# A change to a kernel

A Trainium2 kernel in raw Bass. Each change is traced through the code before it is run; then its result is given, and at the end why.

## The inputs

From the reference program:

~~~python
D_MODEL = 1024
BATCH = 1
SEQ = 256
DEPTH = 1
SSD_INNER = 2 * D_MODEL
SSD_HEAD_DIM = 64
SSD_HEADS = SSD_INNER // SSD_HEAD_DIM
SSD_GROUPS = 8
SSD_HEADS_PER_GROUP = SSD_HEADS // SSD_GROUPS
SSD_STATE = 128
SSD_CONV = 4
SSD_CHUNK = 128
SSD_CONV_DIM = SSD_INNER + 2 * SSD_GROUPS * SSD_STATE
SC_WIDTH = D_MODEL
SC_KERNEL = 3
N_EXPERTS = 64
TOP_K = 8
N_EXPERT_GROUPS = 8
TOPK_EXPERT_GROUPS = 4
D_EXPERT = 256
ROUTED_SCALE = 2.5
MOE_BLOCK = 128
LN_EPS = 1e-5
RMS_EPS = 1e-5
ALPHA = (2.0 * DEPTH) ** 0.25
BETA = (8.0 * DEPTH) ** -0.25
_IN_SIZES = (SSD_INNER, SSD_CONV_DIM, SSD_HEADS, SC_WIDTH, SC_WIDTH, SC_WIDTH, D_MODEL, D_MODEL)
IN_COLS = int(sum(_IN_SIZES))
IN_SPLITS = [int(v) for v in np.cumsum(_IN_SIZES)[:-1]]
DEPTH_2 = 2
HEAD_DIM = 64
FOX_HEADS = 8
FOX_WIDTH = FOX_HEADS * HEAD_DIM
POOL_GROUPS = 4
POOL_WINDOWS = (2, 4, 8, 16)
POOL_WIDTH = D_MODEL - FOX_WIDTH
POOL_GROUP_DIM = POOL_WIDTH // POOL_GROUPS
Q_BLOCK = 128
DECAY_LORA = 64
def setup_inputs(seed=0):
    out = dict(first_inputs(seed))
    for name, value in second_inputs(seed + 1).items():
        if name != "x":
            out[name + "_2"] = value
    return out
def setup_inputs(seed=0):
    import zlib
    import numpy as np
    out = dict(_drawn_inputs(seed))
    spreads = {}
    factors = {'ssd_conv_b': 8.0,
     'ssd_D': 7.569,
     'ssd_norm_w': 2.861,
     'hy_q_gain_2': 4.024,
     'hy_k_gain_2': 4.089,
     'rw_k_k_2': 6.462,
     'rw_ln_b_2': 6.932}
    for name, (base, spread) in spreads.items():
        noise = np.random.default_rng([zlib.crc32(name.encode()), seed]).standard_normal(out[name].shape)
        drawn = base * np.exp(spread * noise) if base else spread * noise
        out[name] = __import__('jax').numpy.asarray(drawn.astype(out[name].dtype))
    for name, factor in factors.items():
        out[name] = (out[name] * factor).astype(out[name].dtype)
    return out
~~~

## The kernel

This version passes the check below. Parts that the changes do not touch are left out, as marked.

~~~python
from contextlib import ExitStack
import concourse.bass as bass
from concourse import mybir
F32 = mybir.dt.float32
F32R = mybir.dt.float32r
I32 = mybir.dt.int32
ALU = mybir.AluOpType
ACT = mybir.ActivationFunctionType
AX_X = mybir.AxisListType.X
P = 128
T = 256
NT = T // P
D = 1024
KC = D // P
INNER = 2 * D
HEADS = 32
GROUPS = 8
HPG = HEADS // GROUPS
HD = 64
# ... lines 20 to 30 left out
CH = 64
# ... lines 32 to 35 left out
EXP_M_HALF = 0.6065306597126334
SLOTS = 6
TW = 2048
BANKS = 8
R_BUFS = (3, 14)
TILE_STAGES = [("ada1", 8), ("z", 8), ("xbc", 16), ("sc", 12), ("gates", 8), ("sc_out", 4), ("gate1a", 2), ("gate1b", 2),
               ("ssd_out", 8),
               ("w_o", 4), ("ada2", 8), ("gate2", 4), ("moe", 3), ("hy_in", 10), ("hy_out", 4),
               ("ffn0", 3 * (D_FF // F_E)), ("rw_r", 4), ("rw_k", 4), ("rw_v", 4), ("rw_o", 4),
               ("ffn1", 3 * (D_FF // F_E))]
UNIT_STAGES = [("ada1", 8), ("h1T", 4), ("z", 8), ("dt", 3), ("xbc", 32), ("sc", 24), ("gates", 16), ("xsT", 8),
# ... lines 47 to 54 stand in the diff
    for name, n in stages:
        out[name] = at
        at += n
    out["end"] = at
    return out
def gate_up_tile(e, half):
    return (3 * e - 1 if e else 0) + half
def down_tile(e, last=False):
    return 3 * e + (2 if last else 4)
TILES = starts(TILE_STAGES)
UNITS = starts(UNIT_STAGES)
N_TILES = TILES["end"]
EXPERTS_BEFORE = {"moe": 0, "ffn0": 1, "ffn1": 1 + D_FF // F_E}
EXPERTS_OF = {"moe": 1, "ffn0": D_FF // F_E, "ffn1": D_FF // F_E}
SPLIT = ("z", "xbc", "sc", "gates", "ssd_out", "sc_out", "w_o", "moe", "hy_in", "hy_out", "ffn0", "rw_r", "rw_k", "rw_v", "rw_o", "ffn1")
ADA_ROWS = {"ada1": 0, "gate1a": 8, "gate1b": 10, "ada2": 12, "gate2": 20}
NEXT = {"ffn0": "rw_r"}
# ... lines 72 to 108 left out
def mu(kind, i, n=0):
# ... lines 110 to 165 left out
def rk(kind, q, i=0):
# ... lines 167 to 176 left out
def build(nc, a, out, dbg=None):
    with ExitStack() as ctx:
# ... lines 179 to 182 left out
        arena = ctx.enter_context(nc.sbuf_tensor("arena", [P, 16 * TW], F32))
# ... lines 184 to 187 left out
        small = ctx.enter_context(nc.sbuf_tensor("small", [P, 520], F32))
# ... lines 189 to 192 left out
        spare = ctx.enter_context(nc.sbuf_tensor("spare", [P, 2, TW], F32))
# ... lines 194 to 196 left out
        def sem(name):
            if name not in sems:
                sems[name] = ctx.enter_context(nc.semaphore(name))
            return sems[name]
        def buf(i, n=1):
            return arena[:, i * TW:(i + n) * TW]
        def rbuf(i, n=1):
            return arena_r[:, (i - R_BUFS[0]) * TW:(i - R_BUFS[0] + n) * TW]
        def tok(ap):
            return ap.rearrange("p (t n) -> p t n", t=NT)
        def feat(ap):
            return ap.rearrange("p (c t) -> p c t", t=T)
        def const(name, n=P):
            return cst[:, CONST[name]:CONST[name] + n]
        def heads(ap, w=HD):
            return ap.rearrange("p (h d) -> p h d", d=w)
        def spread(ap, n):
            return ap.unsqueeze(2).to_broadcast([ap.shape[0], ap.shape[1], n])
        def rows(ap, n):
            return ap.unsqueeze(1).to_broadcast([ap.shape[0], n, ap.shape[1]])
        small_at = starts([("c", 8), ("st", 24), ("mv", 4), ("ms", 2), ("sq", 32), ("rs", 32), ("dt", 64), ("dA", 64),
                           ("dec", 64), ("G", 2 * (EXPERTS + 1)), ("p2", 84), ("one", 1), ("warm", 1)])
        def sml(name, n, off=0):
            at = small_at[name] + off
            return small[:, at:at + n]
# ... lines 222 to 232 left out
        def pb(stage, i):
            return ps[:, bank(stage, i), :]
        def claim(pe, stage, i):
            if use(stage, i):
                pe.wait_ge(sem(f"ps_read{bank(stage, i)}"), use(stage, i))
        def filled(mm, stage, i):
            mm.then_inc(sem(f"ps_full{bank(stage, i)}"), 1)
        def full(eng, stage, i):
            eng.wait_ge(sem(f"ps_full{bank(stage, i)}"), use(stage, i) + 1)
        def read(ins, stage, i):
            ins.then_inc(sem(f"ps_read{bank(stage, i)}"), 1)
        def was_read(eng, stage, i):
            eng.wait_ge(sem(f"ps_read{bank(stage, i)}"), use(stage, i) + 1)
        def modulated(eng, stage, half):
            was_read(eng, stage, 4 * half + 3)
        def all_read(eng, stage, n):
            for i in range(max(0, n - BANKS), n):
                was_read(eng, stage, i)
        def units_in_bank(n, b):
            return (n - b + BANKS - 1) // BANKS
        def slot(stage, i):
            return (TILES[stage] + i) % SLOTS
        def loaded(pe, stage, i, rounds=0):
            pe.wait_ge(sem(f"w_loaded{slot(stage, i)}"), ((TILES[stage] + i) // SLOTS + 1 + rounds) * 16)
        def used(mm, stage, i):
            mm.then_inc(sem(f"w_used{slot(stage, i)}"), 1)
        def splits(stage, i, rounds=0):
# ... lines 260 to 274 left out
            def read(self, ins, stage, i):
                ins.then_inc(sem(f"ps_read{bank(stage, i)}"), 1)
                self.eng.wait_ge(sem(f"ps_read{bank(stage, i)}"), use(stage, i) + 1)
        for s in range(SLOTS):
            sem(f"w_loaded{s}")
            sem(f"w_used{s}")
# ... lines 281 to 285 left out
        hT = feat(buf(4))
# ... lines 287 to 289 left out
        stacked = buf(1)[:, D + 512:D + 512 + T]
# ... lines 291 to 296 left out
        b14, b15 = buf(14), buf(15)
# ... lines 298 to 318 left out
        rt_scores, biased, picked, gsel, part_no, unit = (pairs_of(b14[:, 128 * i:128 * (i + 1)]) for i in range(6))
# ... lines 320 to 367 left out
        hidT_hi, hidT_lo = (rbuf(5)[:, o:o + 512].rearrange("p (t n) -> p t n", t=NT) for o in (1024, 1536))
        hT_hi, hT_lo = feat(rbuf(4)), feat(rbuf(13))
        y_hi, y_lo = feat(rbuf(9, 2)), feat(rbuf(7, 2))
        scv_hi, scv_lo = feat(rbuf(5)), feat(rbuf(11))
        h1_lo = feat(rbuf(3))
        w_hi = [rbuf(i) for i in (9, 10, 11, 12, 7, 8)]
        high3 = [high[:, 0, :], high[:, 1, :], twin_r[:, :]]
        def hi_of(stage, i):
            return w_hi[slot(stage, i)] if stage in ("ffn0", "ffn1") else high3[(TILES[stage] + i) % 3]
        q_tok, k_tok = tok(buf(5)[:, 0:D]), tok(buf(5)[:, D:2 * D])
        v_tok, og = tok(buf(6)[:, 0:D]), tok(buf(6)[:, D:2 * D])
        u_tok = tok(buf(7)[:, 0:D])
        fgate = buf(8, 2)[:, 0:3 * D].rearrange("p (h n) -> p h n", n=3 * P)
        att_tok = tok(buf(9)[:, D:2 * D])
        qT, kTm = feat(buf(10)[:, 0:D]), feat(buf(10)[:, D:2 * D])
        att_l = buf(7)[:, D:2 * D].rearrange("p (s t n) -> p s t n", s=2, t=NT)
        att_p, att_pT = (buf(11)[:, 768 * i:768 * (i + 1)].rearrange("p (s n) -> p s n", s=2) for i in range(2))
        pooledT, catT = feat(buf(12)[:, 0:D]), feat(buf(13))
# ... lines 386 to 406 stand in the diff
        chunk_s = [ap.rearrange("p (h n) -> p h n", n=HD)
                   for ap in (buf(1)[:, D:D + 512], buf(1)[:, D + 512:2 * D], buf(8)[:, 0:512])]
        v_mean = sml("dt", 32)
        def by64(c):
            return slice(CH * c, CH * c + CH)
        def quad(q):
            return q // 2, range(4 * (q % 2), 4 * (q % 2) + 4), slice(512 * (q % 2), 512 * (q % 2) + 512)
        def p2(name, n, off=0):
            return sml("p2", n, P2[name] + off)
# ... lines 416 to 420 left out
        def _(sp):
            def tile(n):
                if n >= SLOTS:
                    sp.wait_ge(sem(f"w_used{n % SLOTS}"), n // SLOTS)
                sp.dma_start(ring[:, n % SLOTS, :], a["weights"][n]).then_inc(sem(f"w_loaded{n % SLOTS}"), 16)
# ... lines 426 to 442 left out
            if dbg:
                for i, (name, ap) in enumerate(dbg):
                    src = {"arena": arena[:], "small": small[:]}[name]
                    sp.dma_start(ap, src).then_inc(sem("dbg"), 16)
                    sp.wait_ge(sem("dbg"), 16 * (i + 1))
        @block.gpsimd
        def _(pool):
            def row(dst, src):
                return pool.dma_start(dst, src.to_broadcast([P, src.shape[1]]))
# ... lines 452 to 457 left out
            pool.dma_start(b15[:, 616:1128], a["router_w"]).then_inc(sem("params1_in"), 16)
            row(rows1, a["rows1"]).then_inc(sem("params1_in"), 16)
            pool.dma_start(sml("p2", 84), a["p2_params"]).then_inc(sem("params1_in"), 16)
# ... lines 461 to 506 left out
            row(buf(7), a["ln1"]).then_inc(sem("ln_in"), 16)
# ... lines 508 to 522 left out
            for s in (3, 4, 5):
                pool.wait_ge(sem(f"w_used{s}"), (TILES["hy_in"] - 1 - s) // SLOTS + 1)
# ... lines 525 to 557 left out
            row(buf(0), a["ln2"]).then_inc(sem("ln_in"), 16)
            pool.wait_ge(sem("combined"), STEPS)
            pool.dma_start(b15[:, 768:1024], a["f_w"]).then_inc(sem("hy_params_in"), 16)
            row(b15[:, 64:200], a["rows2"]).then_inc(sem("hy_params_in"), 16)
            pool.dma_start(b15[:, 256:768], a["pool_w"]).then_inc(sem("hy_params_in"), 16)
            pool.dma_start(b14, a["bands"]).then_inc(sem("hy_params_in"), 16)
            all_read(pool, "hy_out", 4)
            pool.dma_start(buf(0, 2)[:, 0:KC * 288], a["lora1"]).then_inc(sem("lora_in"), 16)
            pool.dma_start(buf(1)[:, 512:512 + D], a["lora2"]).then_inc(sem("lora_in"), 16)
# ... lines 567 to 577 stand in the diff
            clear(0)
            clear(1)
            full(pool, "rk", rk("n", 3, 0))
            full(pool, "rk", rk("n", 3, 1))
            row(buf(12), a["rw_ln"]).then_inc(sem("rw_ln_in"), 16)
            clear(2)
            clear(3)
            pool.wait_ge(sem("rw_ln_in"), 16)
            pool.wait_ge(sem("bonus"), 1)
            all_read(pool, "g2", 4)
            pool_step(pool.tensor_tensor(heads(buf(11)), heads(buf(10)), spread(sml("dec", 32), HD), ALU.mult))
            pool_step(pool.tensor_tensor(heads(buf(11)), heads(buf(11)), spread(v_mean, HD), ALU.add))
            pool_step(pool.tensor_tensor(tok(buf(11)), tok(buf(11)), rows(buf(12)[:, D:2 * D], NT), ALU.add))
            pool_step(pool.tensor_tensor(tok(buf(11)), tok(buf(11)), g_tok, ALU.mult))
            pool_step(pool.tensor_tensor(g_tok, g_tok, rows(buf(12)[:, 0:D], NT), ALU.mult), "y_parts")
# ... lines 593 to 595 left out
        def _(pe):
            late = []
            def carry(mm):
                if late:
                    mm.then_inc(sem(late.pop(0)), 1)
                return mm
            def used_late(stage, i):
                late.append(f"w_used{slot(stage, i)}")
            def split(stage, i, rounds=0):
                pe.wait_ge(sem(f"w_split{slot(stage, i)}"), splits(stage, i, rounds))
# ... lines 606 to 611 left out
            def product_tok(stage, lhs, unit, tile, ready=None):
                for t in range(NT):
                    claim(pe, stage, unit + t)
                for half in range(2):
                    if ready:
                        ready(half)
                    split(stage, tile + half)
                    for t in range(NT):
                        for k in range(4 * half, 4 * half + 4):
                            head, mm = three(pb(stage, unit + t), [part[:, k, tokens(t)] for part in lhs], stage,
                                             tile + half, slice((k % 4) * 512, (k % 4 + 1) * 512),
                                             k == 0, k == KC - 1)
                            if k == 4 * half and t == 0:
                                carry(head)
                        if half:
                            filled(mm, stage, unit + t)
                    if not half:
                        used(mm, stage, tile)
                used_late(stage, tile + 1)
# ... lines 631 to 650 left out
            def small_product(stage, unit, dst, pairs):
                claim(pe, stage, unit)
                for n, (lhs, rhs) in enumerate(pairs):
                    mm = pe.matmul(dst, lhs, rhs, start=(n == 0), stop=(n == len(pairs) - 1))
                    if n == 0 and len(pairs) > 1:
                        carry(mm)
                filled(mm, stage, unit)
# ... lines 658 to 695 left out
            def tokens(t):
                return slice(t * P, (t + 1) * P)
            def experts(stage):
# ... lines 699 to 741 left out
                def step(e, j, rounds=0, first=False, second=False):
                    warm = not first or before > 0
                    gate_up(e, j, rounds, 0, warm)
                    if not first:
                        turn_hidden(e - 1, 1, warm)
                        down(e - 1, down_tile(j - 1), rounds, 0, second, False)
                    gate_up(e, j, rounds, 1, warm)
                    turn_hidden(e, 0, warm)
                    if not first:
                        down(e - 1, down_tile(j - 1), rounds, 1, second, False)
# ... lines 752 to 775 left out
            def count_tokens():
# ... lines 777 to 784 left out
                for t in range(NT):
                    mm = pe.matmul(count_col, picked[:, t, :], ones[:, 0:1], start=(t == 0), stop=(t == NT - 1),
                                   skip_group_check=True)
                mm.then_inc(sem("slots"), 1)
            def rank_experts(k):
                if k == 2:
                    pe.wait_ge(sem("marks"), 2)
                    pe.matmul(rank_sums, ones[0:EXPERTS, :], ranked, start=True, stop=True,
                              skip_group_check=True).then_inc(sem("slots"), 1)
                if k == 4:
                    pe.wait_ge(sem("marks"), 3)
                    pe.matmul(upto_col, le[0:EXPERTS, 0:EXPERTS], extra, start=True, stop=True,
                              skip_group_check=True).then_inc(sem("slots"), 1)
                if k == 7:
# ... lines 799 to 801 left out
                    pe.matmul(owner_sums, ones[0:EXPERTS, :], owned, start=True, stop=True,
                              skip_group_check=True).then_inc(sem("slots"), 1)
            def routed():
# ... lines 805 to 861 left out
                def slot_table(dst, mark):
                    for q in range(16):
                        mm = pe.matmul(dst, token_mark[:, q, :], mark[:, q, :], start=(q == 0), stop=(q == 15),
                                       skip_group_check=True)
# ... lines 866 to 886 left out
            def partial(stage, u):
                claim(pe, stage, 2 * u)
                dst = pb(stage, 2 * u)
                for k in range(KC):
# ... lines 891 to 898 left out
                    if k == 3:
                        used(mm, stage, 2 * u)
                        for half in range(2):
                            r = ADA_ROWS[stage] + 2 * u + half
                            pe.matmul(dst[32 * half:32 * half + 32, 256 * half:256 * half + 256],
                                      ident[0:24, r:r + 1].to_broadcast([24, 32]), ada_bias, start=False, stop=False,
                                      skip_group_check=True)
# ... lines 906 to 924 left out
            def four_chunks(stage):
                def ready(half):
                    was_read(pe, stage, 2 * half)
                    was_read(pe, stage, 2 * half + 1)
# ... lines 929 to 956 left out
            for q in range(16):
# ... lines 958 to 967 left out
                filled(pe.matmul(pb("ssd", 4 * q + 2)[:, 0:256], ident, y_part[:, q % 2, :], start=False, stop=True,
                                 skip_group_check=True), "ssd", 4 * q + 2)
# ... lines 970 to 991 left out
            for j in range(8):
                split("ssd_out", j)
                feat_sum("ssd_out", j, j, (y_hi, y_lo), lambda k: slice(k * P, (k + 1) * P),
                         ready=None if j else lambda k: was_read(pe, "yT", k // 2))
# ... lines 996 to 1027 left out
            for i in range(4):
                src = (q_tok, k_tok)[i // 2]
# ... lines 1030 to 1067 left out
            all_read(pe, "pool", 4)
            for g in range(4):
                small_product("mix", g, pb("mix", g)[:, 0:T], [(pool_w[:, g, :], pooledT[:, g, :])])
# ... lines 1071 to 1073 left out
            all_read(pe, "attT", 2)
            for u in range(2):
                product_tok("hy_out", (hT_hi, hT_lo), 2 * u, 2 * u)
            pe.wait_ge(sem("scaled"), 7)
            turn_tile("f0T", 0)
            pe.wait_ge(sem("f0_ready"), 1)
            turn_tile("f0T", 1)
            all_read(pe, "f0T", 4)
            experts("ffn0")
            pe.wait_ge(sem("acc_read"), 4)
            pe.wait_ge(sem("scaled"), 8)
# ... lines 1085 to 1127 stand in the diff
            pe.wait_ge(sem("rw_tilde"), 3)
# ... lines 1129 to 1134 stand in the diff
            tiles_of = ((0, 0), (1, 1), (0, 1), (1, 0))
            def unit(kind, q, i=0):
                claim(pe, "rk", rk(kind, q, i))
                return pb("rk", rk(kind, q, i))
            def products(q):
                t, pairs, _ = quad(q)
                for ii in range(2):
                    dst = [unit("ab", q, 2 * ii + j) for j in range(2)]
                    for i in range(2):
                        for n, side in enumerate((kTf, bTf)):
                            p, cols = pairs[2 * ii + i], slice((2 * i + n) * P, (2 * i + n + 1) * P)
                            for j, c in tiles_of:
# ... lines 1147 to 1149 left out
                                if i == n == 1 and j != c:
                                    filled(mm, "rk", rk("ab", q, 2 * ii + j))
# ... lines 1152 to 1225 left out
            def chain(c):
                t, at = c // 2, by64(c % 2)
                dst = unit("s", c)
                for h in range(RW_H):
                    p, j, cols = h // 2, h % 2, slice(h * HD, (h + 1) * HD)
                    out = dst[by64(j), p * HD:(p + 1) * HD]
                    pe.matmul(out, b_hat[at, t, cols], u_rw[at, t, cols], start=(p == 0), stop=False,
                              skip_group_check=True)
                    mm = pe.matmul(out, k_hat[at, t, cols], v_rw[at, t, cols], start=False, stop=(c == 0),
                                   skip_group_check=True)
# ... lines 1236 to 1307 left out
        def _(act):
# ... lines 1309 to 1312 left out
            def copy_units(stage, n, dst, func=ACT.Copy):
                for i in range(n):
                    full(act, stage, i)
                    step.read(fn(dst(i), pb(stage, i), func), stage, i)
# ... lines 1317 to 1323 left out
            def round_tile(stage, i, rounds=0, turn=False):
                loaded(act, stage, i, rounds)
                s = slot(stage, i)
                if turn or (stage not in ("ffn0", "ffn1", "moe") and i >= 3):
                    act.wait_ge(sem(f"w_used{slot(stage, i - 3)}"), (TILES[stage] + i - 3) // SLOTS + 1)
                fn(hi_of(stage, i), ring[:, s, :], ACT.Copy).then_inc(sem(f"w_hi{s}"), 1)
            def round_ahead(stage, u, n):
                for i in ((0, 1, 2) if u < 0 else (2 * u + 3, 2 * u + 4)):
                    if i < n:
                        round_tile(stage, i)
# ... lines 1334 to 1336 left out
            def hT_parts(stage, gain=None):
                for i in range(4):
                    full(act, stage, i)
                    if gain is None:
                        fn(rbuf(4)[:, i * 512:(i + 1) * 512], pb(stage, i), ACT.Copy).then_inc(sem("hT_hi"), 1)
# ... lines 1342 to 1348 left out
            def root(n, off=0):
                roots[0] += 1
                act.wait_ge(sem("root_asked"), roots[0])
                step(fn(sml("rs", n, off), sml("sq", n, off), ACT.Sqrt), "root_done")
            scales = [0]
            def centred_rows(t):
                scales[0] += 1
                act.wait_ge(sem("scale_ready"), scales[0])
                fn(x[:, t, :], x[:, t, :], ACT.Identity, bias=sml("ms", 1, t),
                   scale=sml("rs", 1, t)).then_inc(sem("scaled"), 1)
# ... lines 1359 to 1366 left out
            def warm(func):
                step(fn(sml("warm", 1), sml("one", 1), func))
            def experts(stage):
# ... lines 1370 to 1373 left out
                def hidden(e, t, warm=True):
# ... lines 1375 to 1377 left out
                    fn(hidT_hi[:, t, :], ps[:, 6 + t, 0:T], ACT.Copy).then_inc(sem(f"hidT_hi{t}"), 1)
# ... lines 1379 to 1405 left out
            def routed():
# ... lines 1407 to 1412 left out
                def y_rounded(i):
                    if i >= 2:
                        act.wait_ge(sem("combined"), i - 1)
                    for n in range(2):
                        full(act, "moe", mu("y", i, n))
                        fn(y_high[:, i % 2, n * 512:(n + 1) * 512], pb("moe", mu("y", i, n)),
                           ACT.Copy).then_inc(sem("y_high"), 1)
# ... lines 1420 to 1508 left out
            for q in range(16):
# ... lines 1510 to 1518 left out
                if q == 13:
                    was_read(act, "ssd", 4 * (GROUPS - 1) + 2)
                    fn(rbuf(5), buf(11), ACT.Copy).then_inc(sem("scv_hi"), 1)
# ... lines 1522 to 1539 left out
            for j in range(8):
                act.wait_ge(sem("merged"), j + 1)
                fn(hT_hi[:, j, :], ga[:, j, :], ACT.Copy).then_inc(sem("hi_w_o"), 1)
# ... lines 1543 to 1586 left out
            for i in range(10):
# ... lines 1588 to 1597 left out
                if i == 8:
                    act.wait_ge(sem(f"w_used{slot('hy_in', 7)}"), (TILES["hy_in"] + 7) // SLOTS + 1)
                    round_tile("hy_out", 0)
                    act.wait_ge(sem(f"w_used{slot('hy_in', 8)}"), (TILES["hy_in"] + 8) // SLOTS + 1)
# ... lines 1602 to 1630 left out
            fn(rbuf(4)[:, D:2 * D], buf(13)[:, D:2 * D], ACT.Copy).then_inc(sem("hi_catT"), 1)
            for i in range(2):
                full(act, "attT", i)
                fn(rbuf(4)[:, i * 512:(i + 1) * 512], pb("attT", i), ACT.Copy).then_inc(sem("hi_catT"), 1)
            round_tiles("hy_out", 2, 3)
            round_tiles("ffn0", 0, 1)
            root(1, 0)
            scaled_rows()
            root(1, 1)
            hT_parts("f0T", p2("ffn_norm", 8))
            experts("ffn0")
            root(1, 0)
            scaled_rows()
            root(1, 1)
            round_tile("rw_r", 2)
            scaled_feat("r0T", hT, p2("mix_norm", 8, 8))
            def round_variant(n):
# ... lines 1648 to 1693 stand in the diff
                full(act, "artT", i)
# ... lines 1695 to 1700 stand in the diff
                t, _, cols = quad(q)
                for dst, kind in ((u_rw, "z"), (yv, "y0")):
                    full(act, "rk", rk(kind, q))
                    copy_unit(dst[:, t, cols], kind, q)
            def level(q, lv):
                if lv < 5:
                    full(act, "rk", rk(f"x{lv}", q, 1 if 1 <= lv <= 3 else 0))
                    copy_unit(nq[:, q, :, :].rearrange("p h n -> p (h n)"), f"n{lv}", q)
                if lv == 0:
                    read(fn(mq[q][:, :, 1, :], heads(pb("rk", rk("x0", q))), ACT.Copy), "rk", rk("x0", q))
            def solved(q):
                t, _, cols = quad(q)
                for dst, kind in ((a_til, "at"), (u_rw, "u")):
# ... lines 1714 to 1752 left out
        def _(dve):
            step = Steps(dve, "dve_order")
            ts, tt, stt = dve.tensor_scalar, dve.tensor_tensor, dve.scalar_tensor_tensor
            M, A, S = ALU.mult, ALU.add, ALU.subtract
            roots = [0]
            def inverse_root(n, off=0):
                roots[0] += 1
                dve.wait_ge(sem("root_done"), roots[0])
                step(dve.reciprocal(sml("rs", n, off), sml("rs", n, off)))
# ... lines 1762 to 1825 left out
            def rest_of_tile(stage, i, rounds=0):
                s = slot(stage, i)
                dve.wait_ge(sem(f"w_hi{s}"), splits(stage, i, rounds))
                tt(ring_lo[:, s, :], ring[:, s, :], hi_of(stage, i).bitcast(F32), S).then_inc(sem(f"w_split{s}"), 1)
            def rest_ahead(stage, u, n):
                for i in ((0, 1, 2) if u < 0 else (2 * u + 3, 2 * u + 4)):
                    if i < n:
                        rest_of_tile(stage, i)
# ... lines 1834 to 1911 left out
            def experts(stage):
# ... lines 1913 to 1917 left out
                def hidden(e, t):
                    dve.wait_ge(sem(f"hidT_hi{t}"), before + e + 1)
                    tt(hidT_lo[:, t, :], ps[:, 6 + t, 0:T], hidT_hi[:, t, :].bitcast(F32), S).then_inc(sem(f"hidT{t}"), 1)
# ... lines 1921 to 1949 left out
            step(dve.tensor_copy(c_cols, spread(sml("sq", 8), 32)), "c_cols")
# ... lines 1951 to 2214 left out
            step(dve.tensor_reduce(sml("sq", 32), heads(buf(12)), AX_X, A))
# ... lines 2216 to 2224 left out
            def row_max(h):
# ... lines 2226 to 2228 left out
                src = pb("att", 3 * h)[:, 0:3 * P].rearrange("p (b n) -> p b n", n=P)
# ... lines 2230 to 2256 left out
            rest_of_tiles("ffn0", 0, 1)
# ... lines 2258 to 2268 left out
            def ffn(stage):
                experts(stage)
                for i in range(4):
                    cols, t = slice(i % 2 * 512, i % 2 * 512 + 512), i // 2
# ... lines 2273 to 2279 left out
                        if i == 1:
                            ask_rms(0)
            ffn("ffn0")
            rms_of_second("r0_ready")
            rest_of_tile("rw_r", 2)
            def shift(half):
                c = slice(4 * half, 4 * half + 4)
# ... lines 2287 to 2357 stand in the diff
            step(tt(v_mean, v_mean, sml("dec", 32), M), "bonus")
            eye = const("eye", CH)
            def tile_heads(ap, t):
                return heads(tok(ap)[:, t, :])
            def tile_squares(t):
                step(tt(tile_heads(b15, t), tile_heads(b14, t), tile_heads(b14, t), M))
            def tile_spread(t):
                step(dve.tensor_reduce(sml("sq", 16, 16 * t), tile_heads(b15, t), AX_X, A))
                step(ts(sml("sq", 16, 16 * t), sml("sq", 16, 16 * t), 1.0 / HD, GN_EPS, M, A), "root_asked")
            def tile_out(t, first, count, name=None):
                at = slice(first * HD, (first + count) * HD)
                y = yv[:, t, at]
                step(tt(heads(y), heads(y), spread(sml("rs", count, 16 * t + first), HD), M))
                step(tt(y, y, g_tok[:, t, at], M))
                step(tt(y, y, tok(buf(11))[:, t, at], A), name)
# ... lines 2373 to 2382 left out
            def level(q, lv):
                if lv == 0:
                    full(dve, "rk", rk("x0", q))
                    tt(mq[q][:, :, 2, :], mq[q][:, :, 2, :], rows(eye, 8), A).then_inc(sem("rk_x"), 1)
# ... lines 2387 to 2473 left out
def _consts(np):
# ... lines 2475 to 2485 left out
    row, col = j % CH, np.arange(CH)[None, :]
# ... lines 2487 to 2502 left out
    at = [0]
# ... lines 2504 to 2615 left out
~~~

## The check

Each version is built for the chip and then run in the instruction-level simulator with its race detector on. The run must end, and the outputs must be finite and agree with the reference within bounds. A version can fail by a data race, a semaphore race, a deadlock, NaN or inf, wrong values, a read of memory that it has not written, or a refusal by the build. The simulator fills memory that was never written with NaN and refuses most reads of bytes that still belong to an earlier tile. The race detector takes semaphore waits and drains, with what follows from them, as order. Queue order serves between TensorE's matmuls and transposes, except in the row-tile case below; on another engine it does not order a compute instruction's write after an earlier compute instruction's read, whatever the distance. It also counts as data races, when nothing orders them, two engines on one PSUM bank and 32-partition quadrant, reads included; two matmuls from different row tiles of one tiling mode into one bank and quadrant; and two Pool instructions in which different Q7 cores both read or both write the same 16 partitions, the cores being counted from each operand's start partition. A wait on an engine's compute instruction covers its earlier compute instructions. Most reads of SBUF or PSUM bytes last written under another tensor's name are refused, padding included.

## Change 1, to the kernel above

~~~diff
--- before.py
+++ after.py
@@ -47,8 +47,8 @@
                ("BT", 2), ("dec", 2), ("ssd", 64), ("gate1a", 2), ("sc_out", 8), ("gate1b", 2), ("yT", 8), ("ssd_out", 8), ("w_o", 4),
                ("ada2", 8), ("gate2", 4), ("h2T", 4), ("router", 3), ("moe", 0), ("a0T", 4), ("f", 3), ("hy_in", 10), ("qkT", 4),
                ("att", 24), ("pool", 4), ("mix", 4), ("attT", 2), ("hy_out", 4), ("f0T", 4), ("r0T", 4),
-               ("rw_r", 4), ("rw_k", 4), ("rw_v", 4), ("lw", 1), ("la", 1), ("lg", 2), ("w2", 4), ("a2", 4),
-               ("g2", 4), ("L", 4), ("PC", 1), ("artT", 8), ("bT", 4), ("kT", 4), ("rk", 117),
+               ("lwa", 1), ("lg", 3), ("rw_r", 4), ("w2", 4), ("rw_k", 4), ("L", 4), ("PC", 1), ("a2", 4), ("rw_v", 4),
+               ("artT", 8), ("bT", 4), ("kT", 4), ("g2", 4), ("rk", 117),
                ("yoT", 4), ("rw_o", 4), ("f1T", 4)]
 def starts(stages):
     at, out = 0, {}
@@ -386,21 +386,24 @@
         bands = b14.rearrange("p (j g t) -> p j g t", j=NT, g=4)
         pool_w = b15[:, 256:768].rearrange("p (g n) -> p g n", g=4)
         rows2 = b15[:, 64:200]
-        variant = [feat(buf(6)), feat(buf(7))]
-        variant_hi, variant_lo = [feat(rbuf(11)), feat(rbuf(12))], [feat(rbuf(6)), feat(rbuf(7))]
+        variant_at = (6, 13)
+        variant = [feat(buf(i)) for i in variant_at]
+        variant_hi, variant_lo = [feat(rbuf(11)), feat(rbuf(12))], [feat(rbuf(i)) for i in variant_at]
         shifted = feat(buf(5))
         lora1 = buf(0, 2)[:, 0:KC * 288].rearrange("p (k n) -> p k n", n=288)
+        mixed_wag = buf(7).rearrange("p (k n) -> p k n", n=256)
+        mixed_g2 = buf(1)[:, 256:512].rearrange("p (k n) -> p k n", n=32)
         lora2 = buf(1)[:, 512:512 + D]
         lora_wa, lora_g, lora_g2 = b14[:, 0:256], b14[:, 256:512], b14[0:32, 512:768]
         g2a, g2b = b14[:, D:2 * D], b15[0:32, D:2 * D]
-        logw, a_tok, g_tok, r_til, v_rw = tok(buf(11)), tok(buf(12)), tok(spare[:, 0, :]), tok(buf(8)), tok(buf(10))
+        logw, a_tok, g_tok, r_til, v_rw = tok(buf(0)), tok(buf(12)), tok(spare[:, 0, :]), tok(buf(8)), tok(buf(10))
         kk, rkk = tok(buf(13)), tok(spare[:, 1, :])
-        a_til, b_hat, k_hat = tok(buf(6)), tok(buf(3)), tok(buf(9))
+        a_til, b_hat, k_hat = tok(buf(7)), tok(buf(3)), tok(buf(9))
         r_tok = r_til
         p_cum, p_inv = tok(buf(4)), tok(buf(5))
         art = buf(4, 2).rearrange("p (c r t) -> p c r t", r=2, t=T)
         bTf, kTf = feat(buf(11)), feat(buf(12))
-        u_rw, yv = tok(buf(7)), tok(b14)
+        u_rw, yv = tok(buf(6)), tok(b14)
         mq = [b.rearrange("p (h s n) -> p h s n", h=8, s=4) for b in (b15, twin[:, 0:TW], spare[:, 1, :], buf(13))]
         nq = buf(0).rearrange("p (q h n) -> p q h n", q=4, h=8)
         chunk_g = buf(1)[:, 0:D].rearrange("p (c h n) -> p c h n", c=2, n=CH)
@@ -567,11 +570,18 @@
             pool.dma_start(b14[:, D:2 * D], a["g2"][0:P, :]).then_inc(sem("lora_in"), 16)
             pool.dma_start(b15[0:32, D:2 * D], a["g2"][P:160, :]).then_inc(sem("lora_in"), 16)
             row(b15[:, 0:D], a["rw_kk_ka"][:, 0:D]).then_inc(sem("kk_in"), 16)
+            pool.wait_ge(sem("lora_in"), 64)
+            pool.wait_ge(sem(f"w_used{slot('ffn0', 29)}"), (TILES["ffn0"] + 29) // SLOTS + 1)
+            for dst, src, m in ((mixed_wag[:, :, 0:64], lora1[:, :, 0:64], 1), (mixed_wag[:, :, 64:128], lora1[:, :, 64:128], 4),
+                                (mixed_wag[:, :, 128:256], lora1[:, :, 128:256], 5), (mixed_g2, lora1[:, :, 256:288], 5)):
+                pool.tensor_tensor(dst, src, spread(p2("mu", KC, m * KC), src.shape[2]),
+                                   ALU.mult).then_inc(sem("mixed"), 1)
             full(pool, "r0T", 3)
             row(buf(3), a["rw_w0a0"]).then_inc(sem("w0a0_in"), 16)
-            full(pool, "lg", 1)
-            row(buf(6)[:, 0:D], a["rw_kk_ka"][:, D:2 * D]).then_inc(sem("ka_rk_in"), 16)
-            row(buf(7)[:, 0:D], a["rw_rk"]).then_inc(sem("ka_rk_in"), 16)
+            full(pool, "rw_r", 0)
+            row(buf(10)[:, 0:D], a["rw_kk_ka"][:, D:2 * D]).then_inc(sem("ka_in"), 16)
+            pool.wait_ge(sem("rw_tilde"), 3)
+            row(buf(13)[:, 0:D], a["rw_rk"]).then_inc(sem("rk_in"), 16)
             def clear(q):
                 full(pool, "rk", rk("z", q))
                 pool.memset(mq[q][:, :, 0, :], 0.0).then_inc(sem("rk_zero"), 1)
@@ -1085,43 +1095,70 @@
             turn_tile("r0T", 0)
             pe.wait_ge(sem("r0_ready"), 1)
             turn_tile("r0T", 1)
-            for n, stage in enumerate(("rw_r", "rw_k", "rw_v")):
-                for u in range(2):
-                    product_tok(stage, (variant_hi[n % 2], variant_lo[n % 2]), 2 * u, 2 * u,
-                                ready=lambda half: pe.wait_ge(sem("variant_lo"), 2 * n + half + 1))
+            def stream(stage, n, u):
+                product_tok(stage, (variant_hi[n % 2], variant_lo[n % 2]), 2 * u, 2 * u,
+                            ready=lambda half: pe.wait_ge(sem("variant_lo"), 2 * n + half + 1))
             pe.wait_ge(sem("lora_in"), 64)
-            pe.wait_ge(sem("variant"), 8)
-            small_product("lw", 0, pb("lw", 0)[0:64, 0:T], [(lora1[:, k, 0:64], variant[1][:, k, :]) for k in range(KC)])
-            pe.wait_ge(sem("variant"), 10)
-            small_product("la", 0, pb("la", 0)[64:128, 0:T], [(lora1[:, k, 64:128], variant[0][:, k, :]) for k in range(KC)])
-            pe.wait_ge(sem("variant"), 12)
-            small_product("lg", 0, pb("lg", 0)[:, 0:T], [(lora1[:, k, 128:256], variant[1][:, k, :]) for k in range(KC)])
-            small_product("lg", 1, pb("lg", 1)[0:32, 0:T], [(lora1[:, k, 256:288], variant[1][:, k, :]) for k in range(KC)])
-            pe.wait_ge(sem("lora_in"), 64)
-            was_read(pe, "lw", 0)
-            was_read(pe, "la", 0)
-            all_read(pe, "lg", 2)
+            def two_parts(stage, unit, dst, lhs, rhs):
+                if not late:
+                    small_product(stage, unit, dst, [(lhs, rhs)])
+                    return
+                claim(pe, stage, unit)
+                half = rhs.shape[1] // 2
+                carry(pe.matmul(dst[:, 0:half], lhs, rhs[:, 0:half], start=True, stop=True))
+                filled(pe.matmul(dst[:, half:], lhs, rhs[:, half:], start=True, stop=True), stage, unit)
+            def lora_sums(unit, w, moving, last, ready):
+                if not last:
+                    claim(pe, *unit)
+                m = w.shape[2]
+                for k in range(KC):
+                    ready(k)
+                    g = slice(32 * (k % 4), 32 * (k % 4) + 32) if m == 32 else slice(0, P)
+                    open_, close = (3, 4) if m == 32 else (0, KC - 1)
+                    mm = pe.matmul(pb(*unit)[g, 0:T], w[:, k, :], moving[:, k, :], start=not last and k <= open_,
+                                   stop=last and k >= close, skip_group_check=True)
+                    if k == 0:
+                        carry(mm)
+                if last:
+                    filled(mm, *unit)
+            def turned_part(k):
+                if k % 2 == 0:
+                    was_read(pe, "r0T", k // 2)
+            def shifted_part(k):
+                if k % 4 == 0:
+                    pe.wait_ge(sem("shifted"), k // 4 + 1)
+            lora_sums(("lwa", 0), lora1[:, :, 0:128], hT, False, turned_part)
+            lora_sums(("lg", 0), lora1[:, :, 128:256], hT, False, turned_part)
+            lora_sums(("lg", 1), lora1[:, :, 256:288], hT, False, turned_part)
+            pe.wait_ge(sem("mixed"), 4)
+            lora_sums(("lwa", 0), mixed_wag[:, :, 0:128], shifted, True, shifted_part)
+            lora_sums(("lg", 0), mixed_wag[:, :, 128:256], shifted, True, shifted_part)
+            lora_sums(("lg", 1), mixed_g2, shifted, True, shifted_part)
+            stream("rw_r", 0, 0)
+            was_read(pe, "lg", 1)
+            two_parts("lg", 2, pb("lg", 2)[0:32, 0:T], const("sum4", HEADS), stacked)
+            was_read(pe, "lwa", 0)
             for i in range(4):
                 cols, t = slice(i // 2 * 512, i // 2 * 512 + 512), i % 2
                 small_product("w2", i, pb("w2", i), [(lora_wa[0:64, tokens(t)], lora2[0:64, cols])])
-            for i in range(4):
-                cols, t = slice(i // 2 * 512, i // 2 * 512 + 512), i % 2
-                small_product("a2", i, pb("a2", i), [(lora_wa[64:128, tokens(t)], lora2[64:128, cols])])
-            pe.wait_ge(sem("lora_in"), 64)
-            for i in range(4):
-                cols, t = slice(i // 2 * 512, i // 2 * 512 + 512), i % 2
-                small_product("g2", i, pb("g2", i), [(lora_g[:, tokens(t)], g2a[:, cols]),
-                                                     (lora_g2[:, tokens(t)], g2b[:, cols])])
+            stream("rw_r", 0, 1)
+            stream("rw_k", 1, 0)
             pe.wait_ge(sem("logw"), 1)
             for i in range(4):
                 cols, t = slice(i // 2 * 512, i // 2 * 512 + 512), i % 2
-                small_product("L", i, pb("L", i), [(const("cum"), logw[:, t, cols])])
+                two_parts("L", i, pb("L", i), const("cum"), logw[:, t, cols])
             claim(pe, "PC", 0)
             for p in range(8):
                 for t in range(NT):
                     mm = pe.matmul(pb("PC", 0)[:, p * 4 + 2 * t:p * 4 + 2 * t + 2], logw[:, t, p * P:(p + 1) * P],
                                    const("ind", 2), start=True, stop=True)
             filled(mm, "PC", 0)
+            stream("rw_k", 1, 1)
+            for i in range(4):
+                cols, t = slice(i // 2 * 512, i // 2 * 512 + 512), i % 2
+                two_parts("a2", i, pb("a2", i), lora_wa[64:128, tokens(t)], lora2[64:128, cols])
+            for u in range(2):
+                stream("rw_v", 2, u)
             pe.wait_ge(sem("rw_tilde"), 2)
             for p in range(8):
                 turn("artT", p, [src[:, t, p * P:(p + 1) * P] for src in (a_til, r_til) for t in range(NT)])
@@ -1129,6 +1166,11 @@
             turn_all("bT", b_hat, KC)
             pe.wait_ge(sem("rw_tilde"), 4)
             turn_all("kT", k_hat, KC)
+            all_read(pe, "lg", 3)
+            for i in range(4):
+                cols, t = slice(i // 2 * 512, i // 2 * 512 + 512), i % 2
+                small_product("g2", i, pb("g2", i), [(lora_g[:, tokens(t)], g2a[:, cols]),
+                                                     (lora_g2[:, tokens(t)], g2b[:, cols])])
             all_read(pe, "artT", 8)
             all_read(pe, "bT", 4)
             all_read(pe, "kT", 4)
@@ -1648,46 +1690,57 @@
                 for half in range(2):
                     act.wait_ge(sem("variant"), 2 * n + half + 1)
                     at = slice(half * D, (half + 1) * D)
-                    fn(rbuf(11 + n % 2)[:, at], buf(6 + n % 2)[:, at], ACT.Copy).then_inc(sem("variant_hi"), 1)
+                    fn(rbuf(11 + n % 2)[:, at], buf(variant_at[n % 2])[:, at], ACT.Copy).then_inc(sem("variant_hi"), 1)
+            def out_rows(stage, dst, i):
+                full(act, stage, i)
+                step.read(fn(dst[:, i % 2, i // 2 * 512:(i // 2 + 1) * 512], pb(stage, i), ACT.Copy), stage, i)
+            warm(ACT.Tanh)
             round_variant(0)
-            for n, (stage, dst) in enumerate((("rw_r", r_tok), ("rw_k", k_hat), ("rw_v", v_rw))):
-                for i in range(4):
-                    if i == 0 and n == 0:
-                        round_variant(1)
-                    if i % 2 == 0:
-                        round_ahead("rw_r", 2 * n + i // 2, 12)
-                    full(act, stage, i)
-                    if i == 3 and n == 0:
-                        round_variant(2)
-                    step.read(fn(dst[:, i % 2, i // 2 * 512:(i // 2 + 1) * 512], pb(stage, i), ACT.Copy), stage, i)
-                    if i == 1 and n == 2:
-                        root(32)
-            warm(ACT.Tanh)
-            full(act, "lw", 0)
-            step.read(fn(lora_wa[0:64, :], pb("lw", 0)[0:64, 0:T], ACT.Tanh), "lw", 0)
-            full(act, "la", 0)
-            step.read(fn(lora_wa[64:128, :], pb("la", 0)[64:128, 0:T], ACT.Copy), "la", 0)
+            full(act, "lwa", 0)
+            step(fn(lora_wa[0:64, :], pb("lwa", 0)[0:64, 0:T], ACT.Tanh))
+            step.read(fn(lora_wa[64:128, :], pb("lwa", 0)[64:128, 0:T], ACT.Copy), "lwa", 0)
+            round_variant(1)
+            full(act, "lg", 1)
+            step.read(fn(stacked, pb("lg", 1)[:, 0:T], ACT.Copy), "lg", 1)
+            round_ahead("rw_r", 0, 12)
             warm(ACT.Sigmoid)
             full(act, "lg", 0)
             step.read(fn(lora_g, pb("lg", 0)[:, 0:T], ACT.Sigmoid), "lg", 0)
-            full(act, "lg", 1)
-            step.read(fn(lora_g2, pb("lg", 1)[0:32, 0:T], ACT.Sigmoid), "lg", 1)
+            for i in range(2):
+                out_rows("rw_r", r_tok, i)
+            full(act, "lg", 2)
+            step.read(fn(lora_g2, pb("lg", 2)[0:32, 0:T], ACT.Sigmoid), "lg", 2)
+            round_ahead("rw_r", 1, 12)
             all_read(act, "w2", 4)
-            step(fn(buf(11), buf(11), ACT.Sigmoid), "w_sigmoid")
-            all_read(act, "a2", 4)
-            step(fn(buf(12), buf(12), ACT.Sigmoid), "a_sigmoid")
-            copy_units("g2", 4, lambda i: g_tok[:, i % 2, i // 2 * 512:(i // 2 + 1) * 512])
+            step(fn(buf(0), buf(0), ACT.Sigmoid), "w_sigmoid")
+            for i in range(2, 4):
+                out_rows("rw_r", r_tok, i)
+            round_variant(2)
+            round_ahead("rw_r", 2, 12)
+            for i in range(2):
+                out_rows("rw_k", k_hat, i)
+            round_ahead("rw_r", 3, 12)
             warm(ACT.Exp)
             for i in range(4):
                 cols, t = slice(i // 2 * 512, i // 2 * 512 + 512), i % 2
                 full(act, "L", i)
-                act.wait_ge(sem("kk_done"), 1)
                 act.wait_ge(sem("l_before"), i + 1)
                 step(fn(p_cum[:, t, cols], pb("L", i), ACT.Exp))
                 step.read(fn(p_inv[:, t, cols], pb("L", i), ACT.Exp, scale=-1.0), "L", i)
-            step(fn(buf(6), buf(6), ACT.Exp), "p_before")
+            step(fn(buf(7), buf(7), ACT.Exp), "p_before")
             full(act, "PC", 0)
             step.read(fn(sml("G", 32), pb("PC", 0)[:, 0:32], ACT.Exp), "PC", 0)
+            for i in range(2, 4):
+                out_rows("rw_k", k_hat, i)
+            round_ahead("rw_r", 4, 12)
+            root(32)
+            warm(ACT.Sigmoid)
+            all_read(act, "a2", 4)
+            step(fn(buf(12), buf(12), ACT.Sigmoid), "a_sigmoid")
+            act.wait_ge(sem("ka_used"), 1)
+            for i in range(4):
+                out_rows("rw_v", v_rw, i)
+            act.wait_ge(sem("kk_done"), 1)
             for i in range(8):
                 if i == 4:
                     act.wait_ge(sem("rw_tilde"), 4)
@@ -1695,6 +1748,7 @@
                 step.read(fn(buf(4, 2)[:, i * 512:(i + 1) * 512], pb("artT", i), ACT.Copy), "artT", i)
             copy_units("bT", 4, lambda i: buf(11)[:, i * 512:(i + 1) * 512])
             copy_units("kT", 4, lambda i: buf(12)[:, i * 512:(i + 1) * 512])
+            copy_units("g2", 4, lambda i: g_tok[:, i % 2, i // 2 * 512:(i // 2 + 1) * 512])
             def copy_unit(dst, kind, q, i=0):
                 read(fn(dst, pb("rk", rk(kind, q, i)), ACT.Copy), "rk", rk(kind, q, i))
             def value_sums(q):
@@ -2287,71 +2341,80 @@
                 was_read(dve, "r0T", 2 * half)
                 was_read(dve, "r0T", 2 * half + 1)
                 step(tt(shifted[:, c, 1:T], hT[:, c, 0:T - 1], hT[:, c, 1:T], S))
-                step(ts(shifted[:, c, 0:1], hT[:, c, 0:1], -1.0, None, M))
+                step(ts(shifted[:, c, 0:1], hT[:, c, 0:1], -1.0, None, M), "shifted")
             def rest_of_variant(n, half):
                 dve.wait_ge(sem("variant_hi"), 2 * n + half + 1)
-                at = slice(half * D, (half + 1) * D)
-                step(tt(rbuf(6 + n % 2)[:, at], buf(6 + n % 2)[:, at], rbuf(11 + n % 2)[:, at].bitcast(F32), S),
-                     "variant_lo")
-            shift(0)
-            before_use = {2: ("rw_r", 3), 3: ("rw_k", 3), 4: ("rw_v", 3), 5: ("lw", 0)}
-            for n, m in enumerate((0, 2, 3, 1, 4, 5)):
-                if n in before_use:
-                    full(dve, *before_use[n])
-                for c in range(KC):
-                    step(stt(out=variant[n % 2][:, c, :], in0=shifted[:, c, :], scalar=p2("mu", 1, m * KC + c),
+                at, i = slice(half * D, (half + 1) * D), variant_at[n % 2]
+                step(tt(rbuf(i)[:, at], buf(i)[:, at], rbuf(11 + n % 2)[:, at].bitcast(F32), S), "variant_lo")
+            def half_variant(n, half):
+                for c in range(4 * half, 4 * half + 4):
+                    step(stt(out=variant[n % 2][:, c, :], in0=shifted[:, c, :], scalar=p2("mu", 1, (0, 2, 3)[n] * KC + c),
                              in1=hT[:, c, :], op0=M, op1=A), "variant" if c % 4 == 3 else None)
-                    if n == 0 and c == 3:
-                        shift(1)
-                        rest_of_variant(0, 0)
-                if n < 3:
-                    for half in range(1 if n == 0 else 0, 2):
-                        rest_of_variant(n, half)
-                if 1 <= n < 4:
-                    rest_ahead("rw_r", 2 * n - 2, 12)
-                    if n < 3:
-                        rest_ahead("rw_r", 2 * n - 1, 12)
-                if n == 3:
-                    dve.wait_ge(sem("kk_in"), 16)
-                    all_read(dve, "rw_k", 4)
-                    step(tt(kk, k_hat, rows(b15[:, 0:D], NT), M))
-                    step(tt(buf(12), buf(13), buf(13), M))
-                    step(dve.tensor_reduce(sml("sq", 32), heads(buf(12)), AX_X, A))
-                    step(ts(sml("sq", 32), sml("sq", 32), 1e-24, None, ALU.max), "root_asked")
-                    inverse_root(32)
-                    step(tt(heads(buf(13)), heads(buf(13)), spread(sml("rs", 32), HD), M))
-            dve.wait_ge(sem("w0a0_in"), 16)
-            for stage, dst, off in (("w2", logw, 0), ("a2", a_tok, D)):
+            def add_rows(stage, dst, row_at):
                 for i in range(4):
                     cols, t = slice(i // 2 * 512, i // 2 * 512 + 512), i % 2
                     full(dve, stage, i)
-                    step.read(tt(dst[:, t, cols], pb(stage, i), buf(3)[:, off + i // 2 * 512:off + i // 2 * 512 + 512], A),
+                    step.read(tt(dst[:, t, cols], pb(stage, i), buf(3)[:, row_at + i // 2 * 512:row_at + i // 2 * 512 + 512], A),
                               stage, i)
+            shift(0)
+            shift(1)
+            half_variant(0, 0)
+            half_variant(0, 1)
+            rest_of_variant(0, 0)
+            rest_of_variant(0, 1)
+            half_variant(1, 0)
+            half_variant(1, 1)
+            for half in range(2):
+                rest_of_variant(1, half)
+            rest_ahead("rw_r", 0, 12)
+            full(dve, "lwa", 0)
+            full(dve, "lg", 0)
+            full(dve, "lg", 1)
+            dve.wait_ge(sem("w0a0_in"), 16)
+            add_rows("w2", logw, 0)
+            rest_ahead("rw_r", 1, 12)
             dve.wait_ge(sem("w_sigmoid"), 1)
-            step(ts(buf(11), buf(11), -EXP_M_HALF, None, M), "logw")
-            tmp = tok(buf(4))
-            dve.wait_ge(sem("ka_rk_in"), 32)
-            all_read(dve, "rw_r", 4)
-            step(tt(rkk, r_tok, rows(buf(7)[:, 0:D], NT), M))
-            dve.wait_ge(sem("a_sigmoid"), 1)
-            dve.wait_ge(sem("ka_rk_in"), 32)
-            step(stt(out=tmp, in0=a_tok, scalar=-1.0, in1=rows(buf(6)[:, 0:D], NT), op0=A, op1=M))
-            step(stt(out=buf(9), in0=buf(4), scalar=1.0, in1=buf(9), op0=A, op1=M), "kk_done")
-            step(tt(buf(3), buf(13), buf(12), M))
-            step(tt(rkk, rkk, k_hat, M))
+            step(ts(buf(0), buf(0), -EXP_M_HALF, None, M), "logw")
+            full(dve, "rw_r", 3)
+            half_variant(2, 0)
+            half_variant(2, 1)
+            for half in range(2):
+                rest_of_variant(2, half)
+            rest_ahead("rw_r", 2, 12)
+            rest_ahead("rw_r", 3, 12)
             for i in range(4):
                 cols, t = slice(i // 2 * 512, i // 2 * 512 + 512), i % 2
                 full(dve, "L", i)
                 step(tt(a_til[:, t, cols], pb("L", i), logw[:, t, cols], S), "l_before")
+            dve.wait_ge(sem("kk_in"), 16)
+            all_read(dve, "rw_k", 4)
+            step(tt(kk, k_hat, rows(b15[:, 0:D], NT), M))
+            step(tt(buf(12), buf(13), buf(13), M))
+            step(dve.tensor_reduce(sml("sq", 32), heads(buf(12)), AX_X, A))
+            step(ts(sml("sq", 32), sml("sq", 32), 1e-24, None, ALU.max), "root_asked")
+            add_rows("a2", a_tok, D)
+            rest_ahead("rw_r", 4, 12)
+            inverse_root(32)
+            step(tt(heads(buf(13)), heads(buf(13)), spread(sml("rs", 32), HD), M))
+            all_read(dve, "rw_r", 4)
             all_read(dve, "L", 4)
-            rw_mask = const("rw", 2 * CH)
             step(tt(buf(8), buf(8), buf(4), M), "rw_tilde")
             dve.wait_ge(sem("p_before"), 1)
-            step(stt(out=buf(6), in0=buf(13), scalar=-1.0, in1=buf(6), op0=M, op1=M), "rw_tilde")
+            step(stt(out=buf(7), in0=buf(13), scalar=-1.0, in1=buf(7), op0=M, op1=M), "rw_tilde")
+            tmp = tok(buf(4))
+            dve.wait_ge(sem("ka_in"), 16)
+            dve.wait_ge(sem("a_sigmoid"), 1)
+            step(stt(out=tmp, in0=a_tok, scalar=-1.0, in1=rows(buf(10)[:, 0:D], NT), op0=A, op1=M), "ka_used")
+            step(stt(out=buf(9), in0=buf(4), scalar=1.0, in1=buf(9), op0=A, op1=M), "kk_done")
+            step(tt(buf(3), buf(13), buf(12), M))
             step(tt(buf(3), buf(3), buf(5), M), "rw_tilde")
             step(tt(buf(9), buf(9), buf(5), M), "rw_tilde")
+            rw_mask = const("rw", 2 * CH)
+            all_read(dve, "rw_v", 4)
+            dve.wait_ge(sem("rk_in"), 16)
+            step(tt(rkk, r_til, k_hat, M))
+            step(tt(rkk, rkk, rows(buf(13)[:, 0:D], NT), M))
             step(dve.tensor_reduce(sml("dec", 32), heads(spare[:, 1, :]), AX_X, A))
-            all_read(dve, "rw_v", 4)
             step(dve.tensor_reduce(v_mean, heads(buf(10)), AX_X, A))
             step(ts(v_mean, v_mean, 1.0 / HD, None, M))
             step(tt(heads(buf(10)), heads(buf(10)), spread(v_mean, HD), S), "v_centred")
~~~

### Trace

1. The hunks, in order.
 - UNIT_STAGES: `lwa` 1 and `lg` 3 come first, then rw_r, w2, rw_k, L, PC, a2, rw_v, artT, bT, kT, g2, rk.
 - Buffers: variant[1] and its low part go to buffer 13; `mixed_wag` in buf(7), `mixed_g2` in buf(1)[256:512]; logw to buf(0), a_til to buf(7), u_rw to buf(6).
 - Pool: four products (`mixed`), the ka row to buf(10) (`ka_in`), the rk row to buf(13) (`rk_in`).
 - PE: `stream`, `two_parts`, `lora_sums`; small products placed between streams; g2 after kT.
 - ACT and DVE: a new order, with three variants instead of six on DVE; new semaphores `shifted` and `ka_used`; rkk is formed from the scaled operands.

2. Unit total. Old: 12+1+1+2+4+4+4+4+1+8+4+4 = 49 before rk. New: 1+3+4+4+4+4+1+4+4+8+4+4+4 = 49. rk keeps its banks. With r0T at b: lwa b+4, lg b+5..7, rw_r b+8..11, w2 b+12..15, rw_k b+16..19, L b+20..23, PC b+24, a2 b+25..28, rw_v b+29..32, artT b+33..40, bT b+41..44, kT b+45..48, g2 b+49..52.

3. Algebra of the LoRA sums. The old variant was `hT + shifted*mu_m`, with m = 1, 4, 5 for lw, la, lg. The new sum is W.h plus (mu W).shifted, and Pool multiplies by m = 1, 4, 5, 5. `spread(p2("mu", KC, m*KC), n)` gives [P, 8, n], matching the sources. mixed_wag takes 8*256 = 2048 columns. lora1 ends at 2304, which is buf(1) column 256; mixed_g2 takes 256..511, lora2 512..1535 and `stacked` 1536..1791. No overlap.

4. Does Pool overwrite buf(7) while ffn0 still reads rbuf(7)? rbuf(7) is w_hi slot 4. ffn0 starts at tile 101, and 101+29 = 130 has slot 4. The wait is for 130//6+1 = 22. If ffn0 has 30 to 35 tiles, that is its last slot-4 tile; D_FF and F_E are left out. PE reads mixed_wag only after `mixed` >= 4, and `lora_in` 64 is the sum of four DMAs. The four products write disjoint columns and start at partition 0, so each Q7 core keeps its own partitions.

5. PSUM groups of `lora_sums`. Three groups are open at once, in banks b+4, b+5 and b+6. The PSUM page of the Trainium skill says a `first_mm` clears one bank over the quadrants written. For m = 32, k = 0..3 each start in a quadrant of their own; k = 4..7 and the whole second pass accumulate. Each quadrant is started once, and all 128 partitions are written before `stacked` copies them. The contraction is 128 rows throughout, so no two row tiles meet. lg 2 then sums the four quadrants with `sum4`, after `was_read(pe, "lg", 1)`. In `two_parts` the second start clears bits but not the data of the finished first half.

6. Reads of hT and shifted on PE: `was_read(r0T, k//2)` matches two chunks per 512-column unit; `shifted` is raised on the last step of each half, and PE waits for k//4+1.

7. Deadlock by late increments, start. Tile 1 of rw_r is carried by lg 2's first matmul. ACT's `round_ahead(0)` waits for it after having read lg 1, and PE needs only that read. w2's claims need reads of lwa, lg0, lg1, lg2. ACT reads lg 0 and rw_r 0, 1 after round_ahead(0), then lg 2. Closed.

8. Middle. `round_ahead(1)` rounds tiles 5, 6 and needs tiles 2, 3 used. Tile 3 is carried by the first matmul of rw_k unit 0, which needs tile 4 split (rest_ahead(0)), variant_lo 3 and rw_r 0, 1 read; all stand earlier. `round_ahead(2)` needs tile 5, carried by L 0, which needs `logw`. DVE raises that after w_sigmoid, which ACT issues first. `round_ahead(3)` needs tile 7, carried by a2 0. Its claim b+25 needs rw_k 1 read (earlier on ACT); PC's claim needs rw_k 0 read (earlier as well); rw_k unit 1 needs tiles 6, 7 split, given by rest_ahead(1) and (2).

9. End. `round_ahead(4)` rounds tile 11 and needs tile 8, used in the first half of rw_v. Its claims need L 1..3 and PC read; the a2 claims need rw_k 1..3 and L 0 read. ACT does all of these first. DVE waits for that rounding after `add_rows("a2")`, then for root_done, which follows on ACT. Tile 11's late increment goes out with g2's two-pair product at the latest.

10. Variants. The `variant` waits are 1..6, in order. half_variant(2) overwrites buffer 6 after rw_r 3 is full, so PE is done with it. ACT overwrites rbuf(11) after rw_r 3 is full, and its wait on `variant` 5 also covers DVE's reads of it. Buffer 13 takes kk only after all rw_k reads.

11. Moved buffers. logw overwrites lora1 in buf(0) after w2 is full, past the sums that waited on `mixed`. a_til overwrites mixed_wag after L is full. p_cum and p_inv overwrite hT and shifted after `l_before`, which follows half_variant(2) on DVE and the PE sums. nq takes buf(0) after L and PC. u_rw in buf(6) follows the rw_v streams. b14's lora_g and g2a are last read by g2, issued before rk, whose results later fill b14 and b15.

12. ka and rk rows. The ka row enters buf(10) after rw_r 0 is full, so ffn0's use of rbuf(10) is past. DVE waits for ka_in and raises `ka_used`; ACT then writes v_rw. a_sigmoid stands before that wait on ACT, so there is no cycle. The rk row enters buf(13) after rw_tilde 3. Is kk still needed? Its last read, `tt(buf(3), buf(13), buf(12), M)`, comes before increment 3. DVE waits for rk_in before the row is read. Both are written and read under arena's name.

13. Is rkk wrong, as r_til and k_hat are already scaled? r_til = r*exp(L), k_hat = k'*exp(-L), with the same L. The product is r*k', as before, and the factors stay in range: at most 0.607 per token over a chunk of 64 gives an exponent of about 39.

14. tmp in buf(4) overwrites p_cum after the first rw_tilde used it. ACT waits for kk_done before artT writes buf(4), and for rw_tilde 4 before buf(5). g2's claims need bT read, and ACT copies bT, kT, g2 in PE's order. Pool's `all_read(g2)` still holds.

15. Weighing. No fault follows from the printed lines. The riskiest new access is Pool's write into buf(7), closed by the wait on `w_used` for ffn0 tile 29 provided ffn0 has at most 35 tiles. Next is the rk row over kk, closed by `pool.wait_ge(sem("rw_tilde"), 3)`. What remains is hidden users of the swapped buffers in lines left out. The forecast is a pass.

Verdict before the run: it passes the check (chance of passing: 82 in 100).

### Result

The version passed the check. It also gave the right result on a Trainium2 chip.

## Why change 1 passed

A near version deadlocked:

~~~text
DeadlockException: Deadlock detected!
simulate(): machine quiescent with 21 timeline(s) still parked — deadlock:
  Core 0: ACT waits for PE, PE waits for ACT.
  The program has branches, so an instruction said to be still to come may never run.
  Core 0: ACT is stuck at I-13546 (Activation, kernel.py:1363): w_used3 (Sem113) is 22 and must be >= 23. PE I-9079 (Matmult, kernel.py:619) would add 1, but comes 5 instructions after I-9070, where PE is stuck; 4 more instructions would add to it.
[cut]
~~~

From that version to this one:

~~~diff
--- before.py
+++ after.py
@@ -1100,4 +1100,12 @@
                             ready=lambda half: pe.wait_ge(sem("variant_lo"), 2 * n + half + 1))
             pe.wait_ge(sem("lora_in"), 64)
+            def two_parts(stage, unit, dst, lhs, rhs):
+                if not late:
+                    small_product(stage, unit, dst, [(lhs, rhs)])
+                    return
+                claim(pe, stage, unit)
+                half = rhs.shape[1] // 2
+                carry(pe.matmul(dst[:, 0:half], lhs, rhs[:, 0:half], start=True, stop=True))
+                filled(pe.matmul(dst[:, half:], lhs, rhs[:, half:], start=True, stop=True), stage, unit)
             def lora_sums(unit, w, moving, last, ready):
                 if not last:
@@ -1129,5 +1137,5 @@
             stream("rw_r", 0, 0)
             was_read(pe, "lg", 1)
-            small_product("lg", 2, pb("lg", 2)[0:32, 0:T], [(const("sum4", HEADS), stacked)])
+            two_parts("lg", 2, pb("lg", 2)[0:32, 0:T], const("sum4", HEADS), stacked)
             was_read(pe, "lwa", 0)
             for i in range(4):
@@ -1139,5 +1147,5 @@
             for i in range(4):
                 cols, t = slice(i // 2 * 512, i // 2 * 512 + 512), i % 2
-                small_product("L", i, pb("L", i), [(const("cum"), logw[:, t, cols])])
+                two_parts("L", i, pb("L", i), const("cum"), logw[:, t, cols])
             claim(pe, "PC", 0)
             for p in range(8):
@@ -1149,5 +1157,5 @@
             for i in range(4):
                 cols, t = slice(i // 2 * 512, i // 2 * 512 + 512), i % 2
-                small_product("a2", i, pb("a2", i), [(lora_wa[64:128, tokens(t)], lora2[64:128, cols])])
+                two_parts("a2", i, pb("a2", i), lora_wa[64:128, tokens(t)], lora2[64:128, cols])
             for u in range(2):
                 stream("rw_v", 2, u)
~~~

The order could most easily have broken where ACT's rounding waits for a tile whose `w_used` sits in `late`. `product_tok` defers its second tile's increment, and the next carrying matmul posts it. `small_product` carries only `if n == 0 and len(pairs) > 1`, so a single-pair product posts nothing. `two_parts` splits the columns: the first matmul carries, the second does `filled`.

After `stream("rw_r", 0, 0)` tile 1 is owed. ACT's `round_ahead("rw_r", 0, 12)` rounds tile 4 and waits for it, before ACT reads lg 0. Here lg 2, which needs only lg 1's read, posts it.

In the near version lg 2 posts nothing, and the next carrier shown is the rw_r unit 1 head, behind w2. w2 1 claims lg 0's bank, which ACT reads only after that rounding. The message fits: `w_used3` is 22 and must be 23, and the increment lies 5 instructions behind PE's stuck one. That PE is stuck at w2 1 is likely, not named. ACT at `kernel.py:1363` is likely `round_tile`'s `fn`.

L and a2 have like cycles: PC claims rw_k 0's bank, read after `round_ahead("rw_r", 2, 12)`; a2 3 claims L 0's bank, read after `round_ahead("rw_r", 3, 12)`. Those alone were not run. The rule comes from the code; the message confirms it.

The trace in hindsight. Steps 7 to 9 decided it: they name lg 2, L 0 and a2 0 as the carriers of tiles 1, 5 and 7 and check what each needs first, the cycle the near version hit. Step 4 rested on the left-out `D_FF` and `F_E`. The near message likely resolves it: slot 3 at 23 is tile 135, and as rw_r tile 1 it puts rw_r at 134, so ffn0 has 33 tiles, within 30 to 35. The pass also settles, for this run, the doubt in step 15 about hidden users of the swapped buffers. Step 11's remark that rk results later fill b14 and b15 leans partly on left-out lines.

To carry over. When small matmuls are placed between streams whose last slot release is deferred to a later instruction, check for each one whether it really posts the release, and whether any bank claim before the next poster needs a read that the waiting engine issues only afterwards.
